# A change to a kernel

A Trainium2 kernel in Tile. Each change is traced through the code before it is run; then its result is given, and at the end why.

## The inputs

From the reference program:

~~~python
D_MODEL = 1024
BATCH = 1
SEQ = 256
DEPTH = 1
N_META = 16
BLOCK = 128
PAD_FRONT = BLOCK - N_META
HEAD_DIM = 64
FOX_HEADS = 8
SWA_Q_HEADS = 8
SWA_KV_HEADS = 2
WINDOW = 128
N_BUCKETS = 32
MAX_DISTANCE = 128
D_FF = 2816
EPS = 1e-6
NEG = -1e30
FORGET_BIAS_INIT = 2.0
FOX_W = FOX_HEADS * HEAD_DIM
SWA_QW = SWA_Q_HEADS * HEAD_DIM
SWA_KVW = SWA_KV_HEADS * HEAD_DIM
D_IN = 3 * FOX_W + FOX_HEADS + SWA_QW + 2 * SWA_KVW + 2 * D_MODEL
CHUNK = 64
CONV_CH = D_MODEL // 2
CONV_WIDTH = 31
RET_HEADS = 8
RET_DV = (D_MODEL // 2) // RET_HEADS
RET_DK = RET_DV // 2
D_MIX = CONV_CH + RET_HEADS * RET_DV
N_MEM = 256
XATTN_HEADS = 4
XATTN_HEAD_DIM = D_MODEL // XATTN_HEADS
D_FF_2 = 4 * D_MODEL
ROPE_BASE = 10000.0
IN_SPLITS = (CONV_CH, CONV_CH, RET_HEADS * RET_DK, RET_HEADS * RET_DK, RET_HEADS * RET_DV, RET_HEADS * RET_DV)
D_IN_2 = sum(IN_SPLITS)
_drawn_inputs = setup_inputs
def setup_inputs(seed=0):
    out = dict(first_inputs(seed))
    for name, value in second_inputs(seed + 1).items():
        if name != "x":
            out[name + "_2"] = value
    return out
def setup_inputs(seed=0):
    import zlib
    import numpy as np
    out = dict(_drawn_inputs(seed))
    spreads = {}
    factors = {'forget_bias': 2.85,
     'swa_q_norm': 4.727,
     'swa_k_norm': 5.326,
     'swa_sinks': 8.0,
     'norm_mix_w_2': 3.348,
     'conv_b_2': 3.731,
     'conv_ln_w_2': 6.958,
     'conv_ln_b_2': 7.993,
     'ret_gn_w_2': 8.0,
     'norm_xattn_w_2': 8.0,
     'norm_mem_w_2': 8.0,
     'norm_mlp_w_2': 12.037}
    for name, (base, spread) in spreads.items():
        noise = np.random.default_rng([zlib.crc32(name.encode()), seed]).standard_normal(out[name].shape)
        drawn = base * np.exp(spread * noise) if base else spread * noise
        out[name] = __import__('jax').numpy.asarray(drawn.astype(out[name].dtype))
    for name, factor in factors.items():
        out[name] = (out[name] * factor).astype(out[name].dtype)
    return out
~~~

## The kernel

This version passes the check below. Parts that the changes do not touch are left out, as marked.

~~~python
import math
from contextlib import ExitStack
import numpy as np
import concourse.bass as bass
import concourse.tile as tile
from concourse import mybir
from concourse._compat import with_exitstack
F32 = mybir.dt.float32
F32R = mybir.dt.float32r
I32 = mybir.dt.int32
AF = mybir.ActivationFunctionType
ALU = mybir.AluOpType
AX = mybir.AxisListType
P = 128
D = 1024
KD = D // P
SEQ = 256
NMETA = 16
T1 = SEQ + NMETA
TP = 288
XP = 320
LINE = 64
SHIFT, SHIFT1 = 13, 16
WITH_META = ("f1g", "d1", "ka", "fa", "va")
DFF = 2816
MF = DFF // P
DFF2 = 4096
MF2 = DFF2 // P
H = 8
EPS = 1e-6
BIG = 1e30
CH = 2048
LOOK = 4096
LN_EXP = "natural_log_exp_and_others"
SILU = "silu_and_others"
_RATE = (3, 3, 3, 4, 4.8)
def _plan():
    chunks = []
    def tiles(tag, name, m, ks, col, n=P):
        return [((tag, m, k), name, k, col, n) for k in ks]
    def pairs(tag, name, ms, per=2, base=0):
        ms = list(ms)
        for i in range(0, len(ms), per):
            blocks = []
            for m in ms[i : i + per]:
                blocks += tiles(tag, name, m, range(KD), base + m * P)
            chunks.append(blocks)
    def glu(tag, name, ms, off_g, off_u):
        for m in ms:
            blocks = []
            for k in range(KD):
                blocks.append(((tag + "g", m, k), name, k, off_g + m * P, P))
                blocks.append(((tag + "u", m, k), name, k, off_u + m * P, P))
            chunks.append(blocks)
    def down(tag, name, kt, per):
        for m in range(KD):
            for k0 in range(0, kt, per):
                chunks.append(tiles(tag, name, m, range(k0, min(k0 + per, kt)), m * P))
    glu("f1", "ffn1_w_in", range(MF), 0, DFF)
    down("d1", "ffn1_w_out", MF, 11)
    pairs("ka", "w_in", range(4), base=512)
    pairs("qa", "w_in", range(4))
    chunks.append(tiles("fa", "w_in", 0, range(KD), 1536, 8) + tiles("va", "w_in", 0, range(KD), 1024))
    pairs("va", "w_in", (1, 2), base=1024)
    chunks.append(tiles("va", "w_in", 3, range(KD), 1024 + 3 * P) + tiles("kb", "w_in", 0, range(KD), 2056))
    pairs("qb", "w_in", (0, 1, 2, 3), base=1544)
    chunks.append(tiles("vb", "w_in", 0, range(KD), 2184) + tiles("ga", "w_in", 0, range(KD), 2312))
    pairs("ga", "w_in", range(1, 7), base=2312)
    chunks.append(tiles("ga", "w_in", 7, range(KD), 2312 + 7 * P) + tiles("gb", "w_in", 0, range(KD), 3336))
    pairs("gb", "w_in", range(1, 7), base=3336)
    chunks.append(tiles("gb", "w_in", 7, range(KD), 3336 + 7 * P)
                  + tiles("bf", "w_branch_fox", 0, range(4), 0) + tiles("bs", "w_branch_swa", 0, range(4), 0))
    for i in range(1, KD, 2):
        blocks = []
        for m in range(i, min(i + 2, KD)):
            blocks += tiles("bf", "w_branch_fox", m, range(4), m * P)
            blocks += tiles("bs", "w_branch_swa", m, range(4), m * P)
        chunks.append(blocks)
    pairs("wo", "w_out", range(KD))
    glu("f2", "ffn2_w_in", range(MF), 0, DFF)
# ... lines 81 to 84 left out
    for k0 in (0, 4):
        chunks.append([(("rv", 0, k), "w_in_2", k, 1536, 512) for k in range(k0, k0 + 4)])
    pairs("rg", "w_in_2", range(4), base=2048)
    pairs("xk", "xkv_w_2", range(KD))
    for half in range(2):
        for k0 in (0, 4):
            chunks.append([(("xv", half, k), "xkv_w_2", k, 1024 + half * 512, 512) for k in range(k0, k0 + 4)])
    for ks in (range(4, KD), range(4)):
        for m0 in (0, 4):
            blocks = []
            for m in range(m0, m0 + 4):
                blocks += tiles("w2", "w_out_2", m, ks, m * P)
            chunks.append(blocks)
    pairs("xq", "xq_w_2", range(KD))
    pairs("xo", "xo_w_2", range(KD))
    pairs("up", "mlp_up_w_2", range(MF2))
    down("dn", "mlp_down_w_2", MF2, 16)
    at, where, start = 0, {}, []
    for c, blocks in enumerate(chunks):
        off = 0
        for key, _, _, _, n in blocks:
            where[key] = (c, off, n)
            off += n
        assert off <= CH
        start.append((at, off))
        at += off
    ends = []
    for c, blocks in enumerate(chunks):
        last = blocks[-1][0][:2]
        more = c + 1 < len(chunks) and chunks[c + 1][0][0][:2] == last
        e = c + 1 if more else c
        ends.append(start[e][0] + start[e][1])
    return chunks, where, start, ends, at
_CST0 = {"ones": (0, P), "eps": (P, 1), "one": (P + 1, 1), "invf": (P + 2, 1)}
_CST0_N = P + 3
_CST = {}
_CST_N = 0
# ... lines 122 to 124 left out
_CST_P = -(-_CST_N // 64) * 64
_OH_N = 384 + 272
def _bucket(d):
    n = np.maximum(d, 0)
    nf = np.maximum(n, 1).astype(np.float32)
    large = 16 + (np.log(nf / np.float32(16)) / np.float32(math.log(8.0)) * np.float32(16)).astype(np.int32)
    return np.where(n < 16, n, np.minimum(large, 31))
def _constants():
# ... lines 133 to 139 left out
    def put(name, a):
        o, w = _CST[name]
        c[: a.shape[0], o : o + w] = a
# ... lines 143 to 148 left out
    for p in range(P):
        if p % 32 < 16:
            sw[p + 16, p] = -1.0
        else:
            sw[p - 16, p] = 1.0
    put("swap", sw)
# ... lines 155 to 169 left out
    for jt, cols in ((0, np.arange(256)), (1, np.arange(128, 256))):
        jj, ii = (jt * P + np.arange(P))[:, None], cols[None]
        same, later = ii // 64 == jj // 64, ii // 64 > jj // 64
        for h in range(H):
            v = np.where(same, np.exp(lg[h] * np.abs(ii - jj)), np.where(later, np.exp(lg[h] * (ii - jj)), 0.0))
            dec[:, h, (0 if jt == 0 else 256) : (256 if jt == 0 else 384)] = v * 32.0 ** -0.5
    return {"c0": c0, "cst": c, "oh": oh, "ohm": mask, "dec": dec}
_PAR = {}
_PAR_N = 0
# ... lines 179 to 183 left out
def _pack(inp):
    f = np.float32
    a = {k: np.asarray(v) for k, v in inp.items()}
    w = {k: (v[0] if v.ndim == 3 else v) for k, v in a.items()}
    perm = np.concatenate([np.arange(64) + 64 * h for t in range(4) for h in (t, t + 4)])
    wi = w["w_in"]
# ... lines 190 to 192 left out
    w["w_in"] = wi[:, cols]
    w["w_branch_fox"] = w["w_branch_fox"][perm]
    w["w_branch_swa"] = w["w_branch_swa"][perm]
    chunks, _, _, _, total = _plan()
    flat = np.empty(total * P, f)
    at = 0
    for blocks in chunks:
        n = sum(b[4] for b in blocks)
        dst = flat[at * P : (at + n) * P].reshape(P, n)
        o = 0
        for _, name, k, col, bn in blocks:
            dst[:, o : o + bn] = w[name][k * P : (k + 1) * P, col : col + bn]
            o += bn
        at += n
    def feat(m):
        return np.ascontiguousarray(m.T.reshape(KD, P, -1).transpose(1, 0, 2))
    x, meta = a["x"][0], a["meta_tokens"]
    par = np.zeros((P, _PAR_N), f)
    def put(name, v):
        o, n = _PAR[name]
        par[: v.shape[0], o : o + n] = v
    for name, key in (("g_mix", "mix_norm"), ("g_f2", "ffn2_norm"), ("g_mix2", "norm_mix_w_2"),
                      ("g_xa", "norm_xattn_w_2"), ("g_mem", "norm_mem_w_2"), ("g_mlp", "norm_mlp_w_2"), ("g_f", "norm_f_w_2")):
        put(name, a[key].reshape(KD, P).T)
    for name, key in (("fq", "fox_q_norm"), ("fk", "fox_k_norm"), ("sq", "swa_q_norm"), ("sk", "swa_k_norm")):
        put(name, np.concatenate([a[key][0], a[key][0]])[:, None])
    put("fb", a["forget_bias"].reshape(H, 1))
    put("sink", np.broadcast_to(a["swa_sinks"].reshape(1, H), (P, H)))
    put("tab", a["rel_bias_table"])
    put("cw", a["conv_w_2"].reshape(31, 4, P).transpose(2, 1, 0).reshape(P, 124))
    for name, key in (("cb", "conv_b_2"), ("lw", "conv_ln_w_2"), ("lb", "conv_ln_b_2"), ("gn", "ret_gn_w_2")):
        put(name, a[key].reshape(4, P).T)
    out = {
        "ws": flat,
        "xt": feat(np.concatenate([x, meta, a["ffn1_norm"]])),
        "mt": feat(a["mem_2"][0]),
        "par": par,
        "pos": np.ascontiguousarray(np.broadcast_to(a["positions_2"].reshape(1, SEQ), (P, SEQ))),
    }
    out.update(_constants())
    return out
class _Weights:
    def __init__(self, nc, pool, ws):
        self.nc, self.pool, self.ws = nc, pool, ws
        chunks, self.where, self.start, self.ends, self.total = _plan()
        self.shift = [SHIFT1 if blocks[0][0][0] in WITH_META else SHIFT for blocks in chunks]
        self.raw, self.hi, self.lo = {}, {}, {}
        self.loaded = 0
        self.c, self.o = 0, 0
        self.begun = []
        self.done = 0
        self.used = 0
        self.free = 0
        self.beside = None
    def load(self, cuts=None, before=None):
        c = self.loaded
        if c >= len(self.start):
            return
        at, n = self.start[c]
        t = self.pool.tile([P, CH], F32, tag="raw", bufs=3, name=f"raw{c}")
        src = self.ws[at * P : (at + n) * P].rearrange("(p n) -> p n", n=n)
        cuts = cuts or [0, n]
        for i, (a, b) in enumerate(zip(cuts, cuts[1:])):
            if before:
                before(i)
            self.nc.sync.dma_start(t[:, a:b], src[:, a:b])
        self.raw[c] = t
        self.loaded += 1
    def _part(self, tag, c):
        t = self.pool.tile([P, CH + LINE], F32R, tag=tag, bufs=3, name=f"{tag}{c}")
        return t[:, self.shift[c] : self.shift[c] + CH]
    def _high(self, n):
        c, a = self.c, self.o
        at, size = self.start[c]
        if a == 0:
            self.hi[c] = self._part("hi", c)
            self.lo[c] = self._part("lo", c)
        b = min(a + n, size)
        self.nc.scalar.activation(self.hi[c][:, a:b], self.raw[c][:, a:b], AF.Copy)
        self.begun.append((c, a, b))
        self.c, self.o = (c + 1, 0) if b == size else (c, b)
    def piece(self, to, n=1024):
        if to is None or self.done >= to or self.done >= self.total:
            return False
        while sum(self.start[self.free]) <= self.used:
            self.free += 1
        while len(self.begun) < 2 and self.c < min(len(self.start), self.free + 3):
            self._high(n)
        c, a, b = self.begun.pop(0)
        if self.beside:
            self.beside((b - a) / 1024)
        self.nc.vector.tensor_tensor(self.lo[c][:, a:b], self.raw[c][:, a:b], self.hi[c][:, a:b].bitcast(F32),
                                     op=ALU.subtract)
        self.done = self.start[c][0] + b
        if b == self.start[c][1]:
            self.load()
        return True
    def split(self, to, n=1024):
        while self.piece(to, n):
            pass
    def span(self, key, to):
        c, off, _ = self.where[to]
        end = self.ends[c]
        c, off, _ = self.where[key]
        after = c
        while after + 1 < len(self.start) and self.start[after][0] < end:
            after += 1
        return end, max(self.start[c][0] + off + LOOK, self.ends[after])
    def get(self, key):
        c, off, n = self.where[key]
        self.used = max(self.used, self.start[c][0] + off + n)
        return self.hi[c][:, off : off + n], self.lo[c][:, off : off + n]
LATER = object()
class _Core:
    def __init__(self, nc, W):
        self.nc, self.W = nc, W
        self.pending, self.background = [], []
        self.table = None
    def run(self, work, to, n=1024):
        for g in work:
            if not hasattr(g, "__next__"):
                g = g()
                if not hasattr(g, "__next__"):
                    self.W.piece(to, n)
                    continue
            for said in g:
                if said is LATER:
                    self.pending.append(g)
                    break
                self.W.piece(to, n)
    def drain(self):
        while self.pending:
            work, self.pending = self.pending, []
            self.run(work, None)
    def back(self, n, to=None):
        for _ in range(min(n, len(self.background))):
            self.run([self.background.pop(0)], to)
    def step(self, key, mm, evac=(), hook=None, bg=1, last=False, to=None,
             ahead=True):
        W = self.W
        end, to = W.span(key, to or key)
        W.split(end)
        mm()
        if hook:
            W.split(to)
            hook()
        work, self.pending = self.pending, []
        near = (min(to, W.done + 1024) if last else to) if ahead else None
        self.run(work, near)
        self.pending = list(evac) + self.pending
        if last:
            W.split(near)
            self.drain()
        self.back(bg, to)
        if ahead:
            W.split(to)
    def use(self, which):
        if self.table != which:
            self.nc.scalar.preload_act_table_set(which)
            self.table = which
@with_exitstack
def _program(ctx, tc, I, out, probe=None):
    nc = tc.nc
    V, S, T = nc.vector, nc.scalar, nc.tensor
    probe = probe or (lambda name, ap: None)
    ctx.enter_context(tc.manual_schedule())
    base = ctx.enter_context(tc.tile_pool(name="base", bufs=1))
    wpool = ctx.enter_context(tc.tile_pool(name="wpool", bufs=3))
    psum = ctx.enter_context(tc.tile_pool(name="psum", bufs=5, space=bass.MemoryType.PSUM))
    psum_o = ctx.enter_context(tc.tile_pool(name="psum_o", bufs=3, space=bass.MemoryType.PSUM))
    scratch = ctx.enter_context(tc.tile_pool(name="scratch", bufs=1, space=bass.MemoryType.DRAM))
    uid = [0]
    def name(s):
        uid[0] += 1
        return f"{s}_{uid[0]}"
    spare, turn = [True], [0]
    def bank():
        turn[0] = (turn[0] + 1) % 8
        if spare[0] and turn[0] >= 5:
            return bank_o()
        return psum.tile([P, 512], F32, tag="ps", bufs=5, name=name("ps"))
    def bank_o():
        return psum_o.tile([P, 512], F32, tag="po", bufs=3, name=name("po"))
    def tmp(pool, tag, n=TP, bufs=2, dt=F32):
        t = pool.tile([P, -(-n // LINE) * LINE if pool is base else n], dt, tag=tag, bufs=bufs, name=name(tag))
        return t[:, :n]
    W = _Weights(nc, wpool, I["ws"])
    core = _Core(nc, W)
    use, step, background = core.use, core.step, core.background
    par = base.tile([P, 256], F32, name="par")[:, :_PAR_N]
    c0 = base.tile([P, 192], F32, name="c0")[:, :_CST0_N]
    cst = base.tile([P, _CST_P], F32, name="cst")[:, :_CST_N]
    hA = base.tile([P, KD, TP], F32, tag="hA", name="hA")
    hB = base.tile([P, KD, SEQ], F32, name="hB")
    XH = base.tile([P, KD, XP], F32R, name="XH")
    XL = base.tile([P, KD, XP], F32R, name="XL")
    BM = base.tile([P, 2368], F32, tag="BM", name="BM")[:, : H * 290].rearrange("p (h n) -> p h n", h=H)
    cosr = base.tile([P, SEQ], F32, name="cosr")
    sinr = base.tile([P, SEQ], F32, name="sinr")
    def load_x(a, b):
        nc.sync.dma_start(hA[:, a:b, : T1 + 1], I["xt"][:, a:b])
    cuts = (0, 1, 2, 4, 6, 8)
    W.load([256 * c for c in cuts], lambda i: load_x(cuts[i], cuts[i + 1]))
    W.load([0, CH // 2, CH])
    nc.sync.dma_start(c0, I["c0"])
    nc.sync.dma_start(par, I["par"])
    def prm(n, j=0, w=1):
        o, _ = _PAR[n]
        return par[:, o + j : o + j + w]
    def k0(n):
        o, w = _CST0[n]
        return c0[:, o : o + w]
    def kc(n):
        o, w = _CST[n]
        return cst[:, o : o + w]
    def c2(ap):
        return ap.rearrange("p (s c) -> p s c", c=P)
    def backwards(ap):
        return ap[:, :, ::-1]
    def wide(t):
        return t.rearrange("p a b -> p (a b)")
    def mm3(o, w, x, start, stop):
        T.matmul(o, w[0], x[0], start=start, stop=False)
        T.matmul(o, w[0], x[1], start=False, stop=False)
        T.matmul(o, w[1], x[0], start=False, stop=stop)
    def high(h_, src, gain=None):
        if gain is None:
            S.activation(h_, src, AF.Copy)
        else:
            S.activation(h_, src, AF.Copy, scale=gain)
    def low(l_, src, h_, gain=None):
        if gain is None:
            V.tensor_tensor(l_, src, h_.bitcast(F32), op=ALU.subtract)
        else:
            V.scalar_tensor_tensor(l_, src, gain, h_.bitcast(F32), op0=ALU.mult, op1=ALU.subtract)
    def squares(acc, src, m, n):
        if m == 0:
            S.activation(acc, src, AF.Square)
            return lambda: None
        sq = tmp(base, "sq")[:, :n]
        S.activation(sq, src, AF.Square)
        return lambda: V.tensor_tensor(acc, acc, sq, op=ALU.add)
    def finish(hm, m, n, gain, acc, hold=None):
        g = prm(gain, m)
        high(XH[:, m, :n], hm, g)
        if hold is None:
            add = squares(acc[:, :n], hm, m, n)
        yield True
        low(XL[:, m, :n], hm, XH[:, m, :n], g)
        if hold is None:
            add()
        else:
            hold.append(lambda: squares(acc[:, :n], hm, m, n)())
    def rsqrt(dst, src):
        use(LN_EXP)
        S.activation(dst, src, AF.Ln, bias=k0("eps")[: dst.shape[0]])
        S.activation(dst, dst, AF.Exp, scale=-0.5)
    def rms(acc, n):
        ps = bank()
        T.matmul(ps[:, :n], k0("ones"), acc, start=True, stop=True)
        r = tmp(base, "r")
        rsqrt(r[:, :n], ps[:, :n])
        return r
    def xs(k, n=SEQ):
        return XH[:, k, :n], XL[:, k, :n]
    def next_acc():
        return tmp(base, "acc")
    def products(tag, ms, x, evac, ks=range(KD), late=2, out=None, between=(), **kw):
# ... lines 461 to 463 left out
        def mm():
            cut = len(ks) - (late if len(ms) > 1 else 0)
            for part in (ks[:cut], ks[cut:]):
                for i, m in enumerate(ms):
                    for k in part:
                        mm3(out(ps[m]), W.get((tag, m, k)), x(k), k == ks[0], k == ks[-1])
                    if part and part[0] == ks[0] and i < len(between):
                        between[i]()
        step((tag, ms[0], ks[0]), mm, [lambda m=m: evac(m, ps[m]) for m in ms], to=(tag, ms[-1], ks[-1]), **kw)
    def ffn(f, d, n, h, gain, acc_in, acc_out, bg, together):
        with tc.tile_pool(name="ffn" + f, bufs=2, reuse_waits="tile") as pool:
            AH = pool.tile([P, MF, -(-n // LINE) * LINE], F32R, bufs=1, name="AH" + f)[:, :, :n]
            AL = pool.tile([P, MF, -(-n // LINE) * LINE], F32R, bufs=1, name="AL" + f)[:, :, :n]
            r = []
            stat_at = 0 if together else 1
            def stats():
                r.append(rms(acc_in[:, :n], n))
            def up(ms):
                gu = {m: (bank(), bank()) for m in ms}
                def mm():
                    cut = KD - 1 if len(ms) > 1 else KD
                    for part in (range(cut), range(cut, KD)):
                        for m in ms:
                            for k in part:
                                for o, t in zip(gu[m], "gu"):
                                    mm3(o[:, :n], W.get((f + t, m, k)), xs(k, n), k == 0, k == KD - 1)
                def evac(m):
                    g, u = gu[m]
                    while not r:
                        yield LATER
                    gr, s, a = tmp(pool, "gr")[:, :n], tmp(pool, "s")[:, :n], tmp(pool, "a")[:, :n]
# ... lines 495 to 501 left out
                    low(AL[:, m], a, AH[:, m])
                step((f + "g", ms[0], 0), mm, [lambda m=m: evac(m) for m in ms], hook=stats if ms[0] == stat_at else None,
                     bg=bg, last=ms[-1] == MF - 1, to=(f + "g", ms[-1], 0))
            def down(m, ps):
                t = tmp(pool, "t")[:, :n]
                V.scalar_tensor_tensor(t, ps[:, :n], 0.5, r[0][:, :n], op0=ALU.mult, op1=ALU.mult)
                V.tensor_tensor(h[:, m, :n], h[:, m, :n], t, op=ALU.add)
                yield from finish(h[:, m, :n], m, n, gain, acc_out)
            use(LN_EXP)
            if together:
                up((0, 1))
            for m in range(2 if together else 0, MF):
                up((m,))
            for m in range(KD):
                products(d, (m,), lambda k: (AH[:, k], AL[:, k]), down, ks=range(MF), out=lambda t: t[:, :n],
                         bg=bg, last=m == KD - 1)
    def attention_head(pool, st, h, s_of, mask_of, cut):
        def scores():
            ps = bank()
            at, parts = 0, []
            for qt in range(2):
                lhs, rhs = s_of(h, qt)
                n = rhs.shape[-1]
                T.matmul(ps[:, at : at + n], lhs, rhs, start=True, stop=True)
                parts.append(ps[:, at : at + n])
                at += n
            st["s", h] = parts
        def softmax():
            st["p", h] = []
            use(LN_EXP)
            both = []
            for qt, s in enumerate(st.pop(("s", h))):
                p = tmp(pool, "p", 276, bufs=4)[:, : s.shape[-1]]
                mn, sm = tmp(pool, "mn", 1, bufs=4), tmp(pool, "sm", 1, bufs=4)
# ... lines 536 to 540 left out
            for qt, p, sm in both:
                V.reciprocal(sm, sm)
                V.tensor_scalar(p[:, :P], p[:, :P], sm, None, op0=ALU.mult)
                if qt:
                    V.tensor_scalar(p[:, cut : cut + P], p[:, cut : cut + P], sm, None, op0=ALU.mult)
                S.activation(st["pm"][qt][:, h * NMETA : (h + 1) * NMETA], p[:, P : P + NMETA], AF.Copy, scale=sm)
                st["p", h].append(p)
        def rows():
            p0, p1 = st.pop(("p", h))
            ps = bank()
            T.transpose(ps[:, 0:P], p0[:, :P], kc("id"))
            T.transpose(ps[:, P : 2 * P], p1[:, :P], kc("id"))
            T.transpose(ps[:, 2 * P : 3 * P], p1[:, cut : cut + P], kc("id"))
            st["t", h] = ps
        def copy():
            pt = tmp(pool, "pt", 3 * P, bufs=2)
            S.activation(pt, st.pop(("t", h))[:, : 3 * P], AF.Copy)
            st["pt", h] = pt
        def values():
            pt = st.pop(("pt", h))
            t, e = h % 4, h // 4
            o = st["o"][t // 2][64 * e : 64 * e + 64, (t % 2) * SEQ : (t % 2 + 1) * SEQ]
            T.matmul(o, st["v"](h, 0), pt[:, :SEQ], start=t % 2 == 0, stop=False)
            T.matmul(o[:, P:], st["v"](h, 1), pt[:, SEQ:], start=False, stop=False)
        return scores, softmax, rows, copy, values
    def attention_end(pool, st, OH, OL):
# ... lines 567 to 569 left out
        pt = tmp(pool, "pmt", SEQ, bufs=2)
        S.activation(pt, ps[:, :SEQ], AF.Copy)
        yield LATER
        for t in range(4):
# ... lines 574 to 580 left out
    def mixer(acc_in, acc_out):
        with tc.tile_pool(name="mixer", bufs=1, reuse_waits="tile") as pool:
            kz = pool.tile([P, H, T1], F32, tag="kz", name="kz")
            qz = pool.tile([P, H, SEQ], F32, tag="qz", name="qz")
            OFH = pool.tile([P, 4, SEQ], F32R, name="OFH")
            OFL = pool.tile([P, 4, SEQ], F32R, name="OFL")
            ks = pool.tile([P, 2, T1 + 1], F32, name="ks")
            qs = pool.tile([P, 4, SEQ], F32, name="qs")
            vf = pool.tile([P, 2, 512], F32, name="vf")
            vfm = pool.tile([P, 4, P], F32, name="vfm")
            vs = pool.tile([P, 2, P], F32, name="vs")
            vsm = pool.tile([P, 4, P], F32, name="vsm")
            gates = (hB, pool.tile([P, KD, SEQ], F32, name="gb"))
            pmf = [pool.tile([P, P], F32, tag="pm", bufs=4, name=f"pmf{i}") for i in range(2)]
            pms = [pool.tile([P, P], F32, tag="pm", bufs=4, name=f"pms{i}") for i in range(2)]
            gq = pool.tile([P, 2], F32, name="gq")
# ... lines 597 to 609 left out
            def project(tag, ms, evac, n=SEQ, width=P, **kw):
                products(tag, ms, lambda k: xs(k, n), evac, late=1, out=lambda t: t[:width, :n], **kw)
            def head_norm(x, n):
                sq = tmp(pool, "sqh")[:, :n]
                S.activation(sq, x, AF.Square)
                ss = bank()
                T.matmul(ss[:, :n], kc("bd"), sq, start=True, stop=True)
                def root():
                    rc = tmp(pool, "rc")[:, :n]
                    rsqrt(rc, ss[:, :n])
                    return rc
                return root
            def forget(m, ps):
# ... lines 623 to 630 left out
                a, b = lf
                V.scalar_tensor_tensor(a[:, 272:], f[:, :SEQ], 0.0, g[:, :SEQ], op0=ALU.min, op1=ALU.subtract)
                V.scalar_tensor_tensor(a[:, 256:272], f[:, SEQ:], 0.0, g[:, SEQ:], op0=ALU.min, op1=ALU.subtract)
                s = 1
                while s < T1:
# ... lines 636 to 645 left out
            def key_like(ps, write):
                x = tmp(pool, "x", bufs=4)[:, :T1]
                V.tensor_tensor(x, ps[:, :T1], r[0][:, :T1], op=ALU.mult)
                yield
                root = head_norm(x, T1)
                yield LATER
                rc = root()
                yield
                for e in range(2):
                    write(e, slice(64 * e, 64 * e + 64), x, rc)
            def factor(dst, ps, turned):
                order = backwards if turned else lambda ap: ap
                V.tensor_tensor(dst, order(c2(ps[:, :SEQ])), order(c2(r[0][:, :SEQ])), op=ALU.mult)
            def query_like(ps, write, turned=False):
                x = tmp(pool, "x", bufs=4)[:, :SEQ]
                factor(c2(x), ps, turned)
                root = head_norm(x, SEQ)
                yield LATER
                rc = root()
                yield
                write(x, rc)
            def key(m, ps):
                def write(e, q, x, rc):
                    for a, b, o in ((0, P, 0), (P, SEQ, 144), (SEQ, T1, P)):
                        V.scalar_tensor_tensor(kz[q, m + 4 * e, o : o + b - a], x[q, a:b], prm("fk")[q], rc[q, a:b],
                                               op0=ALU.mult, op1=ALU.mult)
                return key_like(ps, write)
            def query(m, ps):
                def write(x, rc):
                    for e in range(2):
                        q = slice(64 * e, 64 * e + 64)
                        V.scalar_tensor_tensor(qz[q, m + 4 * e], x[q], gq[q, 0:1], rc[q], op0=ALU.mult, op1=ALU.mult)
                return query_like(ps, write)
            def key_s(m, ps):
                def write(e, q, x, rc):
                    for a, b, o in ((0, P, 0), (P, SEQ, 145), (SEQ, T1, P)):
                        V.scalar_tensor_tensor(ks[q, e, o : o + b - a], x[q, a:b], prm("sk")[q], rc[q, a:b],
                                               op0=ALU.mult, op1=ALU.mult)
                return key_like(ps, write)
            def query_s(m, ps):
                def write(x, rc):
                    V.scalar_tensor_tensor(qs[:, m], x, gq[:, 1:2], rc, op0=ALU.mult, op1=ALU.mult)
                return query_like(ps, write, True)
            def value(ps, dst, meta):
# ... lines 690 to 699 left out
                yield LATER
                S.activation(dst, c2(vt[:, :SEQ]), AF.Copy)
                meta(vt[:, 2 * P : 3 * P])
            vmask = kc("vmask").rearrange("p (t f) -> p t f", f=P)
            def value_f(m, ps):
                return value(ps, vf[:, :, m * P : (m + 1) * P],
                             lambda vm: V.tensor_tensor(vfm[:, m], vm, vmask[:, m], op=ALU.mult))
            def value_s(m, ps):
                return value(ps, vs, lambda vm: V.tensor_tensor(vsm, vm.unsqueeze(1).broadcast_to((P, 4, P)), vmask,
                                                                op=ALU.mult))
            def gate(i):
                def evac(m, ps):
                    factor(c2(gates[i][:, m]), ps, i == 1)
                return evac
# ... lines 714 to 723 left out
            def filler():
                tag, m, evac, n = fill.pop(0)
                project(tag, (m,), evac, n)
            filler()
# ... lines 728 to 734 left out
            for h in range(H):
                heads.append(attention_head(
                    pool, fox, h, lambda h, qt: (qz[:, h, qt * P : (qt + 1) * P], kz[:, h, : (T1 if qt else 144)]),
                    lambda h, qt: fmask[:, :T1] if qt else fmask[:, 144:288], 144))
            for h in range(H):
                heads.append(attention_head(
                    pool, swa, h,
                    lambda h, qt: (qs[:, h % 4, qt * P : (qt + 1) * P], ks[:, h // 4, : (T1 + 1 if qt else 145)]),
                    lambda h, qt: BM[:, h, :273] if qt else BM[:, h, 145:290], 145))
            total, done = len(fill), 0
            for i in range(18):
# ... lines 746 to 760 left out
            OS = pool.tile([P, 8, SEQ], F32R, tag="kz", name="OS")
            OSH, OSL = OS[:, :4], OS[:, 4:]
# ... lines 763 to 765 left out
            YH = base.tile([P, KD, SEQ], F32R, tag="BM", name="YH")
            YL = pool.tile([P, KD, SEQ], F32R, tag="qz", name="YL")
            def branch(m):
                ps = bank()
                def mm():
                    for k in range(4):
                        mm3(ps[:, :SEQ], W.get(("bf", m, k)), (OFH[:, k], OFL[:, k]), k == 0, k == 3)
                    for k in range(4):
                        mm3(ps[:, SEQ:], W.get(("bs", m, k)), (OSH[:, k], OSL[:, k]), k == 0, k == 3)
                def evac():
                    use(SILU)
                    y = tmp(pool, "y", 256 + T1)
                    for i in range(2):
                        S.activation(gates[i][:, m], gates[i][:, m], AF.Tanh, scale=0.5)
                    for i in range(2):
                        V.scalar_tensor_tensor(y[:, i * SEQ : (i + 1) * SEQ], gates[i][:, m], 1.0,
                                               ps[:, i * SEQ : (i + 1) * SEQ], op0=ALU.add, op1=ALU.mult)
                    V.tensor_tensor(c2(y[:, :SEQ]), c2(y[:, :SEQ]), backwards(c2(y[:, SEQ : 2 * SEQ])), op=ALU.add)
                    high(YH[:, m], y[:, :SEQ])
                    yield
                    low(YL[:, m], y[:, :SEQ], YH[:, m])
# ... lines 787 to 789 left out
            def merge(m, ps):
                V.scalar_tensor_tensor(hB[:, m], ps[:, :SEQ], 0.5, hA[:, m, :SEQ], op0=ALU.mult, op1=ALU.add)
                yield from finish(hB[:, m], m, SEQ, "g_f2", acc_out)
            for m in ((0, 1, 2), (3,), (4,), (5,), (6,), (7,)):
                products("wo", m, lambda k: (YH[:, k], YL[:, k]), merge, last=m[-1] == KD - 1)
    def memory(pool, MH, ML, accm):
        raw = pool.tile([P, KD, SEQ], F32, name="memraw")
        def one(k):
            high(MH[:, k], raw[:, k], prm("g_mem", k))
            add = squares(accm, raw[:, k], k, SEQ)
            yield
            low(ML[:, k], raw[:, k], MH[:, k], prm("g_mem", k))
            add()
        background.append(lambda: nc.sync.dma_start(raw, I["mt"]))
        background.extend([lambda: None] * 3)
        background.extend([lambda k=k: one(k) for k in range(KD)])
    def products_t(tag, j, x, evac, **kw):
        ps = [bank(), bank()]
        def mm():
            for k in range(KD):
                wh, wl = W.get((tag, j, k))
                xh, xl = x(k)
                for i in range(2):
                    t = slice(i * P, (i + 1) * P)
                    T.matmul(ps[i], xh[:, t], wh, start=k == 0, stop=False)
                    T.matmul(ps[i], xl[:, t], wh, start=False, stop=False)
                    T.matmul(ps[i], xh[:, t], wl, start=False, stop=k == KD - 1)
        step((tag, j, 0), mm, [lambda: evac(ps)], **kw)
    def mixer2(acc_in, acc_out, MH, ML, accm, kx, vx, rm, held):
        with tc.tile_pool(name="mixer2", bufs=1, reuse_waits="tile") as pool:
            dec = pool.tile([P, H, 384], F32, tag="dec", name="dec")
            krz = pool.tile([P, H, SEQ], F32, tag="krz", name="krz")
            U = pool.tile([P, 4, 30 + SEQ], F32, name="U")
            cv = pool.tile([P, 4, SEQ], F32, name="cv")
            rq = pool.tile([P, 2, SEQ], F32, name="rqT")
            vr = pool.tile([P, 2, 512], F32, tag="vr", name="vr")
            sg = pool.tile([P, 4, SEQ], F32, name="sg")
            cs = pool.tile([P, 2, SEQ], F32, name="cs")
            rmc = pool.tile([P, 2], F32, name="rmc")
# ... lines 829 to 832 left out
            def stats():
                r.append(rms(acc_in[:, :SEQ], SEQ))
                ps, pc = bank(), bank()
                T.matmul(ps[:, :SEQ], k0("ones"), accm, start=True, stop=True)
                for i in range(2):
                    T.matmul(pc[:, 2 * i : 2 * i + 2], accm[:, i * P : (i + 1) * P], k0("ones")[:, :2], start=True, stop=True)
                rsqrt(rm, ps[:, :SEQ])
                rsqrt(rmc, pc[:, 0:4:2])
            taps, due, rate, turns = [], [0.0], [_RATE[0]], [0]
            def convolve(n):
                while n > 0:
                    some = [t for t in taps if t][:2]
                    if not some:
                        return 0.0
                    m, j = some[turns[0] % len(some)].pop(0)
                    V.scalar_tensor_tensor(cv[:, m], U[:, m, j : j + SEQ], prm("cw", m * 31 + j), cv[:, m],
                                           op0=ALU.mult, op1=ALU.add)
                    turns[0] += 1
                    n -= 1
                return n
            def beside(part):
                due[0] = convolve(due[0] + part * rate[0])
            W.beside = beside
            def glu(ms):
                ab = {m: (bank(), bank()) for m in ms}
                def mm():
                    cut = KD - 1 if len(ms) > 1 else KD
                    for part in (range(cut), range(cut, KD)):
                        for m in ms:
                            for k in part:
                                for o, t in zip(ab[m], "ug"):
                                    mm3(o[:, :SEQ], W.get(("c" + t, m, k)), xs(k), k == 0, k == KD - 1)
                def evac(m):
# ... lines 866 to 876 left out
                    taps.append([(m, j) for j in range(1, 31)])
                step(("cg", ms[0], 0), mm, [lambda m=m: evac(m) for m in ms], hook=stats if ms[0] == 0 else None, bg=0,
                     to=("cg", ms[-1], 0))
            def rotary(ps, emit):
                q, x, y = tmp(pool, "br", SEQ), tmp(pool, "ar", SEQ), tmp(pool, "rx", SEQ)
                S.activation(q, ps[:, :SEQ], AF.Copy)
                sw = bank()
                T.matmul(sw[:, :SEQ], kc("swap"), q, start=True, stop=True)
                V.tensor_tensor(x, ps[:, :SEQ], cs[:, 0], op=ALU.mult)
                yield LATER
                V.tensor_tensor(y, sw[:, :SEQ], cs[:, 1], op=ALU.mult)
                yield from emit(x, y)
            def query(m, ps):
                if m == 0:
                    rr = r[0][:, :SEQ]
                    V.tensor_tensor(cs[:, 0], cosr, rr, op=ALU.mult)
                    V.tensor_tensor(cs[:, 1], sinr, rr, op=ALU.mult)
                def emit(x, y):
                    V.tensor_tensor(rq[:, m], x, y, op=ALU.add)
                    yield
                return rotary(ps, emit)
            def key(m, ps):
                def emit(x, y):
                    V.tensor_tensor(x, x, y, op=ALU.add)
                    yield
                    for i in range(4):
                        q = slice(32 * i, 32 * i + 32)
                        S.activation(krz[q, 4 * m + i], x[q], AF.Copy)
                return rotary(ps, emit)
            def value(ps):
                rt = r[1]
                for i in range(2):
                    S.activation(vr[:, i], ps[i], AF.Copy, scale=rt[:, i : i + 1])
            def gate(m, ps):
                g = tmp(pool, "br", SEQ)
                V.tensor_tensor(g, ps[:, :SEQ], r[0][:, :SEQ], op=ALU.mult)
                use(SILU)
                S.activation(sg[:, m], g, AF.Silu)
            def mem_key(m, ps):
                S.activation(kx[:, m], ps[:, :SEQ], AF.Copy)
            def mem_value(half):
                def evac(ps):
                    for i in range(2):
                        S.activation(vx[:, i, half * 512 : (half + 1) * 512], ps[i], AF.Copy, scale=rmc[:, i : i + 1])
                return evac
            def mx(k):
                return MH[:, k], ML[:, k]
            def row_factor():
                t = pool.tile([P, 2], F32, name="rt")
                ps = bank()
                for i in range(2):
                    T.matmul(ps[:, 2 * i : 2 * i + 2], acc_in[:, i * P : (i + 1) * P], k0("ones")[:, :2], start=True, stop=True)
                rsqrt(t, ps[:, 0:4:2])
                r.append(t)
# ... lines 931 to 934 left out
            for m in range(2):
                products("rq", (m,), xs, query, hook=row_factor if m == 0 else None)
            rate[0] = _RATE[1]
            for m in range(2):
# ... lines 939 to 943 left out
            def filler():
                fill.pop(0)()
            rate[0] = _RATE[3]
            spare[0] = False
            st, yb = {}, [bank_o(), bank_o()]
            def scores(h):
                ps = bank()
                q = rq[:, h // 4]
                T.matmul(ps[:, :SEQ], krz[:, h, :P], q, start=True, stop=True)
                T.matmul(ps[:, SEQ:384], krz[:, h, P:], q[:, P:], start=True, stop=True)
                st[h] = ps
            def decay(h):
                p = tmp(pool, "pd", 384, bufs=4)
                V.tensor_tensor(p, st[h][:, :384], dec[:, h], op=ALU.mult)
                st[h] = p
            def values(h):
                p = st.pop(h)
                t, e = h // 2, h % 2
                o = yb[t // 2][64 * e : 64 * e + 64, (t % 2) * SEQ : (t % 2 + 1) * SEQ]
                v = slice(64 * h, 64 * h + 64)
                T.matmul(o, vr[:, 0, v], p[:, :SEQ], start=t % 2 == 0, stop=False)
                T.matmul(o[:, P:], vr[:, 1, v], p[:, SEQ:], start=False, stop=t % 2 == 1)
# ... lines 966 to 978 left out
            y = pool.tile([P, 4, SEQ], F32, tag="y", name="y")
            sqy = pool.tile([P, 4, SEQ], F32, tag="vr", name="sqy")
            CH_ = pool.tile([P, KD, SEQ], F32R, tag="dec", name="CH")
            CL_ = pool.tile([P, KD, SEQ], F32R, tag="krz", name="CL")
            for i in range(2):
                S.activation(wide(y[:, 2 * i : 2 * i + 2]), yb[i], AF.Copy)
            filler()
            centred = [bank(), bank()]
# ... lines 987 to 1011 left out
                def mm():
                    for m in ms:
                        o = acc2[m // 2][:, (m % 2) * SEQ : (m % 2 + 1) * SEQ]
                        for k in ks:
                            mm3(o, W.get(("w2", m, k)), (CH_[:, k], CL_[:, k]), first and k == ks[0] and m % 2 == 0,
                                not first and k == ks[-1] and m % 2 == 1)
                def evac():
                    i = ms[0]
                    two = wide(hB[:, i : i + 2])
                    V.tensor_tensor(two, two, acc2[i // 2], op=ALU.add)
                    each = [finish(hB[:, m], m, SEQ, "g_xa", acc_out, held if m > 1 else None) for m in ms]
                    while each:
                        each = [g for g in each if next(g, None) is not None]
                        yield
# ... lines 1026 to 1057 left out
    def cross(acc_in, acc_out, kx, vx, rm, held):
        with tc.tile_pool(name="cross", bufs=1, reuse_waits="tile") as pool:
            qx = pool.tile([P, KD, SEQ], F32, name="qx")
            OH = pool.tile([P, KD, SEQ], F32R, name="OXH")
            OL = pool.tile([P, KD, SEQ], F32R, name="OXL")
            r, st = [], {}
            def query(m, ps):
                V.scalar_tensor_tensor(qx[:, m], ps[:, :SEQ], 1.0 / 16.0, r[0][:, :SEQ], op0=ALU.mult, op1=ALU.mult)
            def scores(h):
                ps = bank()
                for qt in range(2):
                    for j in range(2):
                        T.matmul(ps[:, qt * SEQ : (qt + 1) * SEQ], qx[:, 2 * h + j, qt * P : (qt + 1) * P], kx[:, 2 * h + j],
                                 start=j == 0, stop=j == 1)
                st["s", h] = ps
# ... lines 1073 to 1090 left out
            def rows(h):
                ps = bank()
                for qt, p in enumerate(st.pop(("p", h))):
                    for j in range(2):
                        T.transpose(ps[:, j * SEQ + qt * P : j * SEQ + (qt + 1) * P], p[:, j * P : (j + 1) * P], kc("id"))
                pt = tmp(pool, "pt", 512)
                S.activation(pt, ps, AF.Copy)
                st["pt", h] = pt
            def values(h):
                pt = st.pop(("pt", h))
                o = bank()
                for i in range(2):
                    f = slice(h * SEQ + i * P, h * SEQ + (i + 1) * P)
                    for j in range(2):
                        T.matmul(o[:, i * SEQ : (i + 1) * SEQ], vx[:, j, f], pt[:, j * SEQ : (j + 1) * SEQ],
                                 start=j == 0, stop=j == 1)
                st["o", h] = o
            def parts(h):
                o = st.pop(("o", h))
                oh, ol = wide(OH[:, 2 * h : 2 * h + 2]), wide(OL[:, 2 * h : 2 * h + 2])
                high(oh, o)
                yield
                low(ol, o, oh)
            use(LN_EXP)
            def rest():
                for add in held:
                    add()
# ... lines 1118 to 1140 left out
            def last_values():
                values(3)
                core.run([lambda: parts(3)], None)
            def merge(m, ps):
                V.tensor_tensor(hB[:, m], hB[:, m], ps[:, :SEQ], op=ALU.add)
                yield from finish(hB[:, m], m, SEQ, "g_mlp", acc_out)
# ... lines 1147 to 1149 left out
    def mlp(acc_in, acc_out):
        with tc.tile_pool(name="mlp", bufs=2, reuse_waits="tile") as pool:
            AH = pool.tile([P, MF2, SEQ], F32R, bufs=1, name="AHm")
            AL = pool.tile([P, MF2, SEQ], F32R, bufs=1, name="ALm")
            r = []
            def stats():
                q = rms(acc_in[:, :SEQ], SEQ)
                V.tensor_tensor(q[:, :SEQ], q[:, :SEQ], q[:, :SEQ], op=ALU.mult)
                r.append(q)
            def up(m, ps):
                t, a = tmp(pool, "t", SEQ), tmp(pool, "a", SEQ)
                S.activation(t, ps[:, :SEQ], AF.Relu)
                yield
                V.tensor_tensor(a, ps[:, :SEQ], t, op=ALU.mult)
                high(AH[:, m], a)
                yield
                low(AL[:, m], a, AH[:, m])
# ... lines 1167 to 1170 left out
            def down(m, ps):
                t = tmp(pool, "t", SEQ)
                V.tensor_tensor(t, ps[:, :SEQ], r[0][:, :SEQ], op=ALU.mult)
                V.tensor_tensor(hB[:, m], hB[:, m], t, op=ALU.add)
                sq = acc_out[:, :SEQ] if m == 0 else tmp(base, "sq")[:, :SEQ]
                S.activation(sq, hB[:, m], AF.Square)
                S.activation(hB[:, m], hB[:, m], AF.Copy, scale=prm("g_f", m))
                if 0 < m < KD - 1:
                    V.tensor_tensor(acc_out[:, :SEQ], acc_out[:, :SEQ], sq, op=ALU.add)
                if m == KD - 1:
                    squared.append(sq)
# ... lines 1182 to 1194 left out
    def bias_strips(pool):
        oh = pool.tile([P, _OH_N], F32, name="oh")
        ohm = pool.tile([H, _OH_N], F32, name="ohm")
        row = pool.tile([H, _OH_N], F32, name="row")
        drow = scratch.tile([H, _OH_N], F32, name="drow")
        def loads():
            nc.sync.dma_start(oh, I["oh"])
            nc.sync.dma_start(ohm, I["ohm"])
        def bias():
            ps = [bank(), bank()]
            parts = ((0, 384), (384, _OH_N))
            for t, (a, b) in zip(ps, parts):
                T.matmul(t[:H, : b - a], prm("tab", 0, 8), oh[:, a:b], start=True, stop=True)
            yield LATER
            for t, (a, b) in zip(ps, parts):
                V.tensor_tensor(row[:, a:b], t[:H, : b - a], ohm[:, a:b], op=ALU.add)
        def store():
            nc.sync.dma_start(drow, row)
        def strips():
            d = drow[:, :]
            for dst, at, n in ((0, 0, P), (145, P, P), (128, 384, NMETA), (273, 384 + P, NMETA)):
                src = bass.AP(tensor=d.tensor, offset=d.offset + at, ap=[[1, P], [_OH_N, H], [1, n]])
                nc.sync.dma_start(BM[:, :, dst : dst + n], src)
            for c in (144, 289):
                V.tensor_scalar(BM[:, :, c], prm("sink", 0, 8), -1.0, None, op0=ALU.mult)
        nop = lambda: None
        background.extend([loads, nop, nop, nop, bias, nop, nop, store, nop, strips])
    def angles(pool):
        posi = pool.tile([P, SEQ], I32, name="posi")
# ... lines 1224 to 1230 left out
        def ts(o, i, s1, s2, o1, o2):
            add(lambda: V.tensor_scalar(o, i, s1, s2, op0=o1, op1=o2))
        def axpy(o, i, c, b):
            add(lambda: V.scalar_tensor_tensor(o, i, c, b, op0=ALU.mult, op1=ALU.add))
# ... lines 1235 to 1257 left out
        def sines():
            use(SILU)
            S.activation(sinr, a, AF.Sin)
            S.activation(cosr, t, AF.Sin)
# ... lines 1262 to 1278 left out
    with tc.tile_pool(name="early", bufs=1, side="right") as early:
# ... lines 1280 to 1290 left out
    MH = base.tile([P, KD, SEQ], F32R, tag="hA", name="MH")
    ML = base.tile([P, KD, SEQ], F32R, tag="BM", name="ML")
    accm = base.tile([P, SEQ], F32, name="accm")
    rm = base.tile([P, SEQ], F32, name="rm")
    with tc.tile_pool(name="mem", bufs=1, side="right", reuse_waits="tile") as mpool:
# ... lines 1296 to 1301 left out
    with tc.tile_pool(name="kvm", bufs=1, side="right", reuse_waits="tile") as kv:
        kx = kv.tile([P, KD, SEQ], F32, name="kx")
        vx = kv.tile([P, 2, D], F32, name="vx")
# ... lines 1305 to 1312 left out
def kernel(**inputs):
# ... lines 1314 to 1317 left out
    I = {k: nc.dram_tensor(f"in_{k}_dram", v.shape, mybir.dt.from_np(v.dtype), kind="ExternalInput").ap()
         for k, v in arrays.items()}
    out = nc.dram_tensor("out_0_dram", (P, KD, SEQ), F32, kind="ExternalOutput").ap()
# ... lines 1321 to 1326 left out
~~~

## The check

Each version is built for the chip and then run in the instruction-level simulator with its race detector on. The run must end, and the outputs must be finite and agree with the reference within bounds. A version can fail by a data race, a semaphore race, a deadlock, NaN or inf, wrong values, a read of memory that it has not written, or a refusal by the build. The simulator fills memory that was never written with NaN and refuses most reads of bytes that still belong to an earlier tile. Tile gives a tile its slot at its first write; tiles of one tag take their slots in the order in which the code first writes them, while other ready work may be reordered; a deadlock over slots is found when the kernel is built.

## Change 1, to the kernel above

~~~diff
--- before.py
+++ after.py
@@ -235,7 +235,17 @@
     def __init__(self, nc, pool, ws):
         self.nc, self.pool, self.ws = nc, pool, ws
         chunks, self.where, self.start, self.ends, self.total = _plan()
-        self.shift = [SHIFT1 if blocks[0][0][0] in WITH_META else SHIFT for blocks in chunks]
+        self.shift = [(SHIFT1, SHIFT1) if blocks[0][0][0] in WITH_META else (SHIFT, SHIFT) for blocks in chunks]
+        odd = [s for s in range(LINE // 2) if s % 4]
+        for c, blocks in enumerate(chunks):
+            if blocks[0][0][0] == "f1g":
+                s = odd.pop(0)
+                self.shift[c] = (s, s + LINE // 2)
+            elif blocks[0][0][0] == "d1":
+                if not odd:
+                    odd = [t + LINE // 2 for t in range(LINE // 2) if t % 4][-6:] + [t for t in range(16) if t % 4][:8]
+                s = odd.pop(0)
+                self.shift[c] = (s, s)
         self.raw, self.hi, self.lo = {}, {}, {}
         self.loaded = 0
         self.c, self.o = 0, 0
@@ -259,8 +269,12 @@
         self.raw[c] = t
         self.loaded += 1
     def _part(self, tag, c):
-        t = self.pool.tile([P, CH + LINE], F32R, tag=tag, bufs=3, name=f"{tag}{c}")
-        return t[:, self.shift[c] : self.shift[c] + CH]
+        return self.pool.tile([P, CH + LINE], F32R, tag=tag, bufs=3, name=f"{tag}{c}")
+    def _halves(self, a, b):
+        return [(a, CH // 2), (CH // 2, b)] if a < CH // 2 < b else [(a, b)]
+    def _cols(self, t, c, a, b):
+        at = self.shift[c][a // (CH // 2)]
+        return t[:, at + a : at + b]
     def _high(self, n):
         c, a = self.c, self.o
         at, size = self.start[c]
@@ -268,7 +282,8 @@
             self.hi[c] = self._part("hi", c)
             self.lo[c] = self._part("lo", c)
         b = min(a + n, size)
-        self.nc.scalar.activation(self.hi[c][:, a:b], self.raw[c][:, a:b], AF.Copy)
+        for i, j in self._halves(a, b):
+            self.nc.scalar.activation(self._cols(self.hi[c], c, i, j), self.raw[c][:, i:j], AF.Copy)
         self.begun.append((c, a, b))
         self.c, self.o = (c + 1, 0) if b == size else (c, b)
     def piece(self, to, n=1024):
@@ -281,8 +296,9 @@
         c, a, b = self.begun.pop(0)
         if self.beside:
             self.beside((b - a) / 1024)
-        self.nc.vector.tensor_tensor(self.lo[c][:, a:b], self.raw[c][:, a:b], self.hi[c][:, a:b].bitcast(F32),
-                                     op=ALU.subtract)
+        for i, j in self._halves(a, b):
+            self.nc.vector.tensor_tensor(self._cols(self.lo[c], c, i, j), self.raw[c][:, i:j],
+                                         self._cols(self.hi[c], c, i, j).bitcast(F32), op=ALU.subtract)
         self.done = self.start[c][0] + b
         if b == self.start[c][1]:
             self.load()
@@ -301,7 +317,7 @@
     def get(self, key):
         c, off, n = self.where[key]
         self.used = max(self.used, self.start[c][0] + off + n)
-        return self.hi[c][:, off : off + n], self.lo[c][:, off : off + n]
+        return self._cols(self.hi[c], c, off, off + n), self._cols(self.lo[c], c, off, off + n)
 LATER = object()
 class _Core:
     def __init__(self, nc, W):
~~~

### Trace

1. The diff, hunk by hunk.
 - `_Weights.__init__`: `self.shift` becomes one pair per chunk. Chunks starting with tag `f1g` get `(s, s + 32)`, `d1` chunks get `(s, s)`, and all others keep 16 or 13 twice.
 - `_part`: returns the whole `[P, 2112]` F32R tile of tag `hi` or `lo`, bufs=3, instead of a shifted slice.
 - `_halves`, `_cols`: new helpers that cut a range at column 1024 and place logical columns in the tile.
 - `_high`: the ScalarE copy from `raw` to `hi` goes through both helpers.
 - `piece`: the VectorE subtract into `lo` does the same.
 - `get`: the matmul operands come from `_cols`.
 - No PSUM bank, semaphore, tag, bufs value or DMA is altered.

2. Does the list of shifts run out? `odd = [s for s in range(LINE // 2) if s % 4]` keeps 24 of 0..31: 1, 2, 3, 5, ..., 29, 30, 31. `glu("f1", ..., range(MF), ...)` makes MF = 2816/128 = 22 chunks, each starting with key `("f1g", m, 0)`. The first pops 1 and the second 2. The 22nd pops 29, since the last three entries are 29, 30, 31. Two entries remain, 30 and 31.
 `down("d1", "ffn1_w_out", MF, 11)` makes 8 × 2 = 16 chunks, all after the `f1g` ones. The first two take 30 and 31. At the third the list is empty and is refilled with `[-6:]` = 57, 58, 59, 61, 62, 63 plus the first eight of 1, 2, 3, 5, 6, 7, 9, 10, 11, and so on. That is 14 entries for 14 chunks, so every `pop(0)` has something to take.

3. Does a shifted range leave the tile? The tile has CH + LINE = 2112 columns. An `f1g` chunk holds 16 blocks of 128, or 2048 columns. Its worst pair is (29, 61), whose second half ends at 61 + 2048 = 2109. A `d1` chunk holds 11 × 128 = 1408 columns, and the worst shift 63 ends at 1471. The others end at 16 + 2048 = 2064 at most. All are inside 2112.

4. Can the two halves of one tile overlap? For the first chunk, pair (1, 33), half 0 lies at 1..1024 and half 1 at 33 + 1024 = 1057 up to 2080. Columns 1025..1056 form a gap. For a middle chunk, such as the 12th, the popped value is 15 and the pair is (15, 47), giving 15..1038 and 1071..2094. The last gives 29..1052 and 1085..2108. In the `f1g` chunks the second shift is always larger, so the halves are apart.

5. Is the unwritten gap ever read? The readers are `piece`, which reads `hi`, and the matmuls through `get`. `_cols` selects the shift from the start column only, so a range straddling 1024 in a chunk with two different shifts would read wrong columns. In `f1g` chunks the blocks start at 0, 128, ..., 1920, each 128 wide. The block at 896 ends at logical 1024, physical s + 1024, exactly the end of half 0. The block at 1024 gives `1024 // 1024` = 1 and physical s + 32 + 1024, where half 1 starts. No block straddles.
 The chunk with `fa` starts with eight blocks of 8 columns, so its `va` blocks start at 64 + 128k; the one at 960 does straddle. Its pair is (16, 16), so the same base serves both sides. Its start has key `fa`, which neither new branch matches. That question ends with equal members of the pair.

6. Do writer and reader place the same logical column alike? `_high` and `piece` first pass through `_halves(a, b)`. With n = 1024 the trips are (0, 1024) and (1024, 2048) for `f1g`: `a < 1024 < b` is false on both, so one range comes back each time. For `d1` the trips are (0, 1024) and (1024, 1408). A larger n would give two ranges cut at 1024, each with its own shift. In `_high` and `piece` the split of `_cols` by start column therefore always sees a range within one half. Logical column 1500 of the first chunk is written at 33 + 1500 and read at 33 + off with the same index 1. The largest start is below 2048, so the index is never 2.

7. Are the operands legal? `self._cols(self.hi[c], c, i, j).bitcast(F32)` is a slice of a tile followed by the same bitcast used before. Odd element starts give byte offsets such as 4, and the Trainium skill asks only that an operand start at a multiple of its element size, 4 bytes for fp32. Weights at odd offset 13 already served as the stationary F32R operand and, in `products_t`, as the moving one. The step remains 1 and the shapes match on both sides: 1024 columns in `raw`, `hi` and `lo`. Both VectorE inputs start at partition 0, so no quadrant differs.

8. Does slot reuse become unsafe now that successive owners of a slot use different columns? Tag `hi` has 3 slots; chunk 3 (shifts 5, 37) follows chunk 0 (1, 33). Its half 0, at 5..1028, touches columns 1025..1028 that chunk 0 left blank, plus columns its matmuls read. The first is harmless because nothing read there. The second needs a wait on chunk 0's matmuls. The dependency comes from the tile's recorded accesses and its release, and `while sum(self.start[self.free]) <= self.used` with `self.c < min(len(self.start), self.free + 3)` still holds the writer behind chunk 0's last `get`. Those counters use logical columns from `self.start`, untouched by the shift. A read in chunk 3 covers only bytes that chunk 3 wrote, by step 6.

9. Could a slot deadlock appear? `_part` still creates `hi` then `lo` at `a == 0`, and the first writes stay in order of c. The instruction count is the same, since `_halves` returned one range in every trip above. `raw` loads are still triggered by `if b == self.start[c][1]`. The cycle of waits is the old one.

10. Is anything else dependent on `self.hi[c]` being pre-shifted? In the printed lines only `_high`, `piece` and `get` touch `hi` and `lo`, and all three were moved. Left-out parts of `products`, `ffn` and others are seen to use `W.get` where printed; unseen lines are not guessed at. `self.shift` has no other printed user besides `_cols`. The pair form is indexed everywhere it is read.

11. Weighing. Only the physical columns of split weights move; values, order and counts remain. The riskiest new access is the `get` of the `f1g` block at logical 1024, just past the gap, and it closes with `at = self.shift[c][a // (CH // 2)]` matching the placement in `_high` and `piece`. The next is the end bound 2109 against 2112. No fault is found, so the forecast is that the version passes, with the residual doubt in unseen lines.

Verdict before the run: it passes the check (chance of passing: 95 in 100).

### Result

The version passed the check. It also gave the right result on a Trainium2 chip.

## Why change 1 passed

A near version read memory that it had not written, or went out of bounds:

~~~text
RuntimeError: Attempt to read data for sbuf tensor hi1_131 (id: 21) accessed memory that's partially uninitialized
~~~

From that version to this one:

~~~diff
--- before.py
+++ after.py
@@ -271,4 +271,6 @@
     def _part(self, tag, c):
         return self.pool.tile([P, CH + LINE], F32R, tag=tag, bufs=3, name=f"{tag}{c}")
+    def _halves(self, a, b):
+        return [(a, CH // 2), (CH // 2, b)] if a < CH // 2 < b else [(a, b)]
     def _cols(self, t, c, a, b):
         at = self.shift[c][a // (CH // 2)]
@@ -281,5 +283,6 @@
             self.lo[c] = self._part("lo", c)
         b = min(a + n, size)
-        self.nc.scalar.activation(self._cols(self.hi[c], c, a, b), self.raw[c][:, a:b], AF.Copy)
+        for i, j in self._halves(a, b):
+            self.nc.scalar.activation(self._cols(self.hi[c], c, i, j), self.raw[c][:, i:j], AF.Copy)
         self.begun.append((c, a, b))
         self.c, self.o = (c + 1, 0) if b == size else (c, b)
@@ -294,6 +297,7 @@
         if self.beside:
             self.beside((b - a) / 1024)
-        self.nc.vector.tensor_tensor(self._cols(self.lo[c], c, a, b), self.raw[c][:, a:b],
-                                     self._cols(self.hi[c], c, a, b).bitcast(F32), op=ALU.subtract)
+        for i, j in self._halves(a, b):
+            self.nc.vector.tensor_tensor(self._cols(self.lo[c], c, i, j), self.raw[c][:, i:j],
+                                         self._cols(self.hi[c], c, i, j).bitcast(F32), op=ALU.subtract)
         self.done = self.start[c][0] + b
         if b == self.start[c][1]:
~~~

The risky place is the pair of shifts in the `f1g` chunks. `_cols` picks one shift from the start column, so an uncut range with a < 1024 < b lands wholly under the first shift, while `get` reads blocks from column 1024 on with a shift 32 larger.

The near version lacked only `_halves`. For a range that does not straddle 1024 `_halves` returns `[(a, b)]`, so the two versions differ only on straddling ranges; the error therefore shows that one occurred. The message names `hi1_131`, likely the `hi` tile of chunk 1, whose pair is (2, 34). The callers that set the piece length are left out. As an example, a range (512, 1536) written uncut fills up to column 1537, and the next range starts at 34 + 1536 = 1570. Columns 1538 to 1569 stay unwritten, yet the block at 1408 is read at 1442 to 1569. The reader is likely a matmul, because the subtract in `piece` used the same wrong placement as the write.

Here `for i, j in self._halves(a, b):` cuts both the copy and the subtract at 1024, so each sub-range has one shift and matches `get`. The blocks of an `f1g` chunk are 128 wide and never straddle. The rule, that writer and reader must use the same placement, comes from the code; the refusal comes from the message. This version also ran right on the chip; the near version there: not run.

The trace in hindsight. The forecast was right. Step 6 decided it by comparing placement in `_high`, `piece` and `get`, with `_halves` as the cut.

Step 6 is incomplete: "With n = 1024 the trips are (0, 1024) and (1024, 2048) for `f1g`" holds only under its own condition, and the near run shows that a range in `hi1_131` straddled 1024. The step named only a larger n as the exception, while a shorter first piece followed by one of 1024 also straddles, and callers that may pass another n are left out.

Step 9 is false on "The instruction count is the same": a straddling range now issues two copies and two subtracts instead of one each. Step 11 repeats the error with "values, order and counts remain".

The recounts in steps 2, 3, 4 and 8 hold: 24 entries, 22 `f1g` chunks, 16 `d1` chunks, end 2109 within 2112, chunk 3 at (5, 37). The pass settles, for this build, the doubt about slot cycles.

To carry over. When one tile is given different column shifts for its two halves and the shift is chosen from a range's start, check that every writing range is cut at the boundary, including ranges whose length is set by callers, and that no reading block straddles it.
